# A change to a kernel

A Trainium2 kernel in raw Bass. Each change is traced through the code before it is run; then its result is given, and at the end why.

## The inputs

From the reference program:

~~~python
D_MODEL = 1024
BATCH = 1
SEQ = 256
DEPTH = 2
GRID_W = 64
CTX_LEN = 256
HEAD_DIM = 64
A_HEADS = 8
A_KV_HEADS = 2
ROPE_THETA = 10000.0
Q_BLOCK = 128
B_HEADS = 4
WIN_ROWS_MAX = 8
WIN_COLS = 16
C_CH = 256
C_SHORT = 3
C_POS_BANDS = 16
C_POS_DIM = 2 * C_POS_BANDS + 1
C_FILTER_HIDDEN = 64
C_DECAY_TARGET = 1e-2
C_FAST_DECAY = 0.3
C_SLOW_DECAY = 1.5
A_W = A_HEADS * HEAD_DIM
A_KV_W = A_KV_HEADS * HEAD_DIM
B_W = B_HEADS * HEAD_DIM
MIX_W = A_W + B_W + C_CH
A_Q0 = 0
A_K0 = A_Q0 + A_W
A_V0 = A_K0 + A_KV_W
B_Q0 = A_V0 + A_KV_W
B_K0 = B_Q0 + B_W
B_V0 = B_K0 + B_W
C0 = B_V0 + B_W
PROJ_W = C0 + 3 * C_CH
N_EXPERTS = 64
TOP_K = 8
N_GROUPS = 8
TOPK_GROUPS = 4
EXPERT_HIDDEN = 128
SHARED_HIDDEN = 256
ROUTED_SCALE = 2.5
DN_ALPHA = (2 * DEPTH) ** 0.25
DN_BETA = (8 * DEPTH) ** -0.25
LN_EPS = 1e-6
RMS_EPS = 1e-6
kernel_name = "hybrid_dit_gqa_natten_hyena_moe"
F32 = jnp.float32
~~~

The reference program's inputs, by name, type and shape:

~~~text
x: float32 [1, 256, 1024]
c: float32 [1, 1024]
ctx: float32 [1, 256, 1024]
c_ctx: float32 [1024]
ada_w: float32 [2, 1024, 6144]
ada_b: float32 [2, 6144]
w_in: float32 [2, 1024, 2304]
q_gain: float32 [2, 64]
k_gain: float32 [2, 64]
nat_rpb: float32 [2, 4, 15, 31]
hy_conv_w: float32 [2, 3, 768]
hy_conv_b: float32 [2, 768]
hy_f_w1: float32 [2, 33, 64]
hy_f_b1: float32 [2, 64]
hy_f_w2: float32 [2, 64, 64]
hy_f_b2: float32 [2, 64]
hy_f_w3: float32 [2, 64, 512]
hy_freq: float32 [2, 2, 64]
hy_skip: float32 [2, 256]
w_out: float32 [2, 1024, 1024]
ln1_g: float32 [2, 1024]
ln1_b: float32 [2, 1024]
router_w: float32 [2, 1024, 64]
router_b: float32 [2, 64]
exp_w1: float32 [2, 64, 1024, 128]
exp_w3: float32 [2, 64, 1024, 128]
exp_w2: float32 [2, 64, 128, 1024]
sh_w1: float32 [2, 1024, 256]
sh_w3: float32 [2, 1024, 256]
sh_w2: float32 [2, 256, 1024]
ln2_g: float32 [2, 1024]
ln2_b: float32 [2, 1024]
~~~

## The kernel

This version passes the check below. Parts that the changes do not touch are left out, as marked.

~~~python
import math
from contextlib import ExitStack
import concourse.bass as bass
import numpy as np
from concourse import mybir
F32 = mybir.dt.float32
BF16 = mybir.dt.bfloat16
F32R = mybir.dt.float32r
I32 = mybir.dt.int32
U32 = mybir.dt.uint32
ALU = mybir.AluOpType
ACT = mybir.ActivationFunctionType
AX = mybir.AxisListType
P = 128
DEPTH = 2
D = 1024
KD = D // P
SEQ = 256
# ... lines 19 to 32 left out
POS = 2 * BANDS + 1
FHID = 64
HALF = 512
TILES = 4
STREAMS = ((0, 1), (2, 3))
# ... lines 38 to 121 left out
for _n, _w in (("ident", P), ("cos", 2 * 32), ("sin", 2 * 32), ("iota", SEQ), ("iota_expert", 1), ("key_row", DEPTH * EXPERTS), ("key", DEPTH),
               ("starts", DEPTH * (EXPERTS + 1)),
               ("before8", 64), ("high", TILES), ("low", TOP_K), ("plus", 3), ("pick", 8)):
    CONST[_n] = (_at, _at + _w)
    _at += _w
CONST_W = _at
# ... lines 128 to 133 left out
def constants():
# ... lines 135 to 139 left out
    tab = np.zeros((P, CONST_W), np.float32)
    def put(a, table, name, v):
        a[:, table[name][0]:table[name][1]] = v
    put(tab, CONST, "ident", np.eye(P))
    put(tab, CONST, "cos", np.cos(ang).reshape(2, P, 32).transpose(1, 0, 2).reshape(P, 64))
    put(tab, CONST, "sin", np.sin(ang).reshape(2, P, 32).transpose(1, 0, 2).reshape(P, 64))
    put(tab, CONST, "iota", np.arange(SEQ))
# ... lines 147 to 149 left out
    put(tab, CONST, "key_row", keys.reshape(1, DEPTH * EXPERTS))
    tab[0:EXPERTS, CONST["key"][0]:CONST["key"][1]] = keys.T
    put(tab, CONST, "starts", np.concatenate([strip_starts(l) for l in range(DEPTH)]))
    put(tab, CONST, "iota_expert", np.arange(P)[:, None])
    g = np.arange(GROUPS)
    put(tab, CONST, "before8", (g[None, :] < g[:, None]).reshape(1, 64))
    put(tab, CONST, "high", np.arange(TILES)[None, :] * P * TOP_K + np.arange(P)[:, None] // 16 * 16 * TOP_K)
    put(tab, CONST, "low", np.arange(P)[:, None] % 16 * TOP_K + np.arange(TOP_K)[None, :] + 1)
    for h in (0, 1):
        for w in (0, 1):
            for v in (0, 1):
                tab[32 * (2 * w + h) + v, CONST["pick"][0] + 4 * h + 2 * w + v] = 1.0
    tab[2 * 32:4 * 32, CONST["plus"][0]] = 1.0
    tab[0:2 * 32, CONST["plus"][0] + 2] = 1.0
# ... lines 164 to 188 left out
    return {"tab": tab, "once": once, "dft": dft, "mask": np.ascontiguousarray(mask),
            "pos": np.ascontiguousarray(z), "decay": np.ascontiguousarray(both)}
# ... lines 191 to 226 left out
def plan():
# ... lines 228 to 240 left out
    for l in range(DEPTH):
# ... lines 242 to 255 left out
        for t in range(TILES)[2 if l else 0:]:
# ... lines 257 to 259 left out
        for t in range(TILES):
# ... lines 261 to 272 left out
        for i in range(n + PV_LAG):
# ... lines 274 to 276 left out
            if l == 0 and i in ADA_JOBS:
                jobs.add(("ada", ADA_JOBS.index(i)), "vector")
# ... lines 279 to 305 left out
        jobs.add(("pos", l), "vector")
# ... lines 307 to 319 left out
def last_job(it):
    kind, l = it[0], it[1]
    return {"mixc": ("yh", l, 1), "wo": ("wo", l, TILES - 1, 1),
            "win": (("q", l, TILES - 1), ("kv", l, TILES - 1), ("bqk", l, 3), ("c", l, 3), ("c", l, 5))[it[-1] if kind == "win" else 0]}[kind]
# ... lines 324 to 328 left out
def hybrid_backbone(nc, a, out, scratch):
# ... lines 330 to 334 left out
    with ExitStack() as ctx:
        def sb(name, cols, dt=F32, rows=P):
            return ctx.enter_context(nc.sbuf_tensor(name, [rows, cols], dt))
        def sem(name):
            return ctx.enter_context(nc.semaphore(name))
        X = sb("residual", TILES * D)[:, :].rearrange("p (t d) -> p t d", t=TILES)
        HN = sb("tokens_h", TILES * D)[:, :].rearrange("p (t d) -> p t d", t=TILES)
        HT = sb("features_h", KD * HALF)[:, :].rearrange("p (k t) -> p k t", k=KD)
        QKV = sb("qkv", TILES * D)[:, :].rearrange("p (t d) -> p t d", t=TILES)
        BQK_ = sb("b_qk", 4 * HALF)
# ... lines 345 to 355 left out
        TAB = sb("tab", CONST_W)
        GAIN = sb("gains", DEPTH * 2 * HEAD)[:, :].rearrange("p (l w d) -> p l w d", l=DEPTH, w=2)
        HYC = sb("hyena_columns", DEPTH * 26)[:, :].rearrange("p (l c) -> p l c", l=DEPTH)
# ... lines 359 to 365 left out
        SIL = sb("silu_a", HIDDEN)
        ACTV = sb("expert_act", HIDDEN)
        ACTT = sb("expert_act_T", P)
        CS = sb("cond", KD * 2)[:, :].rearrange("p (k v) -> p k v", k=KD)
        STAT = sb("stats", TILES * 12)[:, :].rearrange("p (t c) -> p t c", t=TILES)
        MV = sb("mean_var", TILES * 2)[:, :].rearrange("p (t c) -> p t c", t=TILES)
# ... lines 372 to 378 left out
        P8 = sb("choice_keys", TILES * 8)[:, :].rearrange("p (t j) -> p t j", t=TILES)
        G16 = sb("gate_parts", 3 * 2 * TOP_K, BF16)[:, :].rearrange("p (w t j) -> p w t j", w=3, t=2)
        G8 = sb("choice_gates", TILES * 8)[:, :].rearrange("p (t j) -> p t j", t=TILES)
        PSB = sb("slot_and_block", 4 * TILES * 8, I32)[:, :].rearrange("p (w c) -> p w c", w=4)
# ... lines 383 to 395 left out
        QN = HN[:, 0:3, :].rearrange("p t d -> p (t d)")[:, 0:4 * 640].rearrange("p (t h d) -> p t h d", t=4, h=10)
        MASK_SB = HN[:, 2, 512:1024].rearrange("p (t c) -> p t c", t=2)
        SQ = HN[:, 3, 0:640].rearrange("p (h d) -> p h d", h=10)
        RP = PT.rearrange("p s c -> p (s c)")[:, 0:640].rearrange("p (w h d) -> p w h d", w=2, h=10)
        P_ = (PB[:, 0, :], PB[:, 1, :], HN[:, 3, 0:HALF], HN[:, 3, HALF:D])
# ... lines 401 to 408 left out
        YSB = HN
        Y_REST = X[:, 0:2, :]
        Y_HIGH = [HN[:, s_, :].bitcast(BF16)[:, 1:2 * D:2] for s_ in (0, 1)]
        Y_MID = [X[:, s_, :].bitcast(BF16)[:, 1:2 * D:2] for s_ in (0, 1)]
        Y_LOW = [HN[:, 2 + s_, :].bitcast(BF16)[:, 0:D] for s_ in (0, 1)]
        RT = CP_[:, 0:12 * 256].rearrange("p (a c) -> p a c", a=12)
        SG = PB.rearrange("p s c -> p (s c)")[:, 0:2 * SHARED].rearrange("p (s c) -> p s c", s=2)
        SAW = MROW.rearrange("p s c -> p (s c)").rearrange("p (t c) -> p t c", t=TILES)
        GROW = KA0[:, :].bitcast(BF16)[:, 0:HALF].rearrange("p (s t) -> p s t", s=2)
        ST = PT.rearrange("p s c -> p (s c)")[:, 0:8 * P].rearrange("p (s h t) -> p s h t", s=4, h=2)
        ONE_S = [HN[:, s_, :].bitcast(BF16)[:, 0:TOP_K * P].rearrange("p (j c) -> p j c", j=TOP_K) for s_ in (0, 1)]
        ONE_B = [[HN[:, s_, :].bitcast(BF16)[:, TOP_K * P:TOP_K * (P + n)].rearrange("p (j c) -> p j c", j=TOP_K) for s_ in (0, 1)] for n in BLOCKS]
        ONE_X = [[HN[:, 2 + s_, :].bitcast(BF16)[:, 0:2 * TOP_K * n].rearrange("p (j w c) -> p j w c", j=TOP_K, w=2)
                  for s_ in (0, 1)] for n in BLOCKS]
        ONE_G = [X[:, g_, :].bitcast(BF16)[:, 0:3 * TOP_K * BLOCKS[1]].rearrange("p (j w c) -> p j w c", j=TOP_K, w=3)
# ... lines 424 to 430 left out
        CSP = [m[:, :].rearrange("p (k v) -> p k v", k=KD // 2) for m in (SIL, ACTT)]
# ... lines 432 to 434 left out
        FW3 = BQK_[0:FHID, 0:D].rearrange("p (l c) -> p l c", l=DEPTH)
        POS_SB = BQK_[0:POS, D:D + SEQ]
        FW1 = BQK_[0:POS, 1280:1280 + DEPTH * FHID].rearrange("p (l c) -> p l c", l=DEPTH)
        FW2 = BQK_[0:FHID, 1408:1408 + DEPTH * FHID].rearrange("p (l c) -> p l c", l=DEPTH)
        FCOL = BQK_[0:FHID, 1536:1536 + DEPTH * 4].rearrange("p (l c) -> p l c", l=DEPTH)
# ... lines 440 to 444 left out
        def const(name):
            return TAB[:, CONST[name][0]:CONST[name][1]]
# ... lines 447 to 455 left out
        def ada_home(at):
            if at < ADA_FRONT:
                return ADAW[:, at % ADA_RING]
            if at % 3 == 2:
                return QKV[:, :, 0:HALF]
            m = (CP_[:, 4 * C_CH:12 * C_CH], item(("mixc", 0))[:, 0:8 * SEQ])[at % 3]
            return m.rearrange("p (j c) -> p j c", j=4)
        def ada_arrived(at):
            if at < ADA_FRONT:
                return ada_in[at % ADA_RING], 16 * (at // ADA_RING + 1)
            return ada_in[at % 3], 16 * (ADA_FRONT // ADA_RING + (at - ADA_FRONT) // 3 + 1)
# ... lines 467 to 481 left out
        PS = [ctx.enter_context(nc.psum_tensor(f"bank{i}", [P, HALF], F32)) for i in range(8)]
# ... lines 483 to 491 left out
        consts_in = sem("consts_in")
        once_in = sem("once_in")
        filt2_in = sem("filter_decay_and_spectrum_in")
        filt_in = sem("filter_tables_in")
        x_in = sem("x_in")
# ... lines 497 to 521 left out
        h_ready = sem("h_ready")
        h_stored = sem("h_stored")
        qn_ready = sem("qk_normed")
        u_ready = sem("hyena_u_ready")
        yf_ready = sem("hyena_product_ready")
        pads_ready = sem("pads_ready")
        sums_inverted = sem("prob_sums_inverted")
        p_ready = sem("probs_ready")
        max_ready = sem("neg_max_ready")
        o_filled = sem("attention_product_done")
        o_read = sem("attention_output_ready")
        counts = sem("choice_then_counts_then_ends_ready")
        onehot = sem("block_then_slot_onehots_ready")
        onehot_b = sem("block_onehots_ready")
        logits = sem("router_logits_ready")
        logits_read = sem("router_logits_read")
        onehot_used = sem("onehots_used")
        list_ready = sem("block_list_ready")
        sg_ready = sem("shared_silu_ready")
        sb_ready = sem("shared_factor_ready")
        sh_ps = sem("shared_products_done")
        sy_read = sem("shared_outputs_read")
        sa_ready = sem("shared_act_ready")
        sw_in = sem("shared_weights_in")
        zeroed = sem("conditions_bias_and_gathered_rows_zeroed")
        gates_ready = sem("choice_gates_ready")
        onehot_g = sem("gate_onehots_ready")
        idx_ready = sem("token_list_ready")
        gathered = [sem(f"choice_gathered{i}") for i in range(4)]
        choice_used = sem("choice_added")
        sums_ready = sem("routed_sums_ready")
        diag_ready = sem("gate_diagonals_ready")
        sum_read = sem("row_sums_read")
        moves = sem("index_waits_passed")
        shared_added = sem("shared_rows_added")
        y_sent = sem("expert_rows_in_dram")
        out_ready = sem("output_ready")
        out_sent = sem("output_sent")
        loop = [{n: sem(f"{n}_{l}") for n in (
            *(f"w13_in{i}" for i in range(RING_X[l])), *(f"w2_in{i}" for i in range(RING_X[l])),
            *(("y_out0", "y_out1", "y_out2", "y_out3") if l < DEPTH - 1 else ("rows_ready", "combined", "y_rest", "y_parts")),
            "x_in0", "x_in1", "x_in2", "x_in3", "indices_copied",
            "xT_ps", "xT_scalar", "xT_vector", "ab_ps", "silu", "act", "actT_ps", "actT", "y_ps", "y_scalar",
            "y_vector")} for l in range(DEPTH)]
        h_dram, y_dram, mod_dram = scratch
        y_rows = y_dram.rearrange("(t p j) d -> t p j d", p=P, j=TOP_K)
        block = ctx.enter_context(nc.Block())
        @block.sync
# ... lines 570 to 586 stand in the diff
                    sp.wait_ge(ada_used, at - ADA_RING + 1)
                elif at >= ADA_FRONT + 3:
                    sp.wait_ge(bank_filled, jobs.filled(("ada", (at - ADA_FRONT - 3) // 2)))
                load(ada_home(at), a["ada_w"][l].rearrange("(p k) (g j c) -> p k g j c", k=KD, g=ADA_GROUPS, j=4)[:, k, G],
                     ada_arrived(at)[0])
            def ring_load(n):
                it = items[n]
                if n >= RING:
                    sp.wait_ge(bank_filled, jobs.filled(last_job(items[n - RING])))
                if n == RING - 1:
                    sp.wait_ge(by_vector, jobs.of[("filK", DEPTH - 1, 1, 1)][2])
                if n >= RING and items[n - RING][0] == "win" and items[n - RING][2] == 4:
                    sp.wait_ge(by_vector, jobs.of[("yh", items[n - RING][1], 1)][2])
                if n >= RING and items[n - RING][0] == "mixc":
                    sp.wait_ge(bias_used, items[n - RING][1] + 1)
                s, kind, dst = ring_in[n % RING], it[0], ring(n)
                if kind == "win":
# ... lines 604 to 607 left out
                    for at, c, n_ in parts:
                        load(d[:, :, at:at + n_], w[:, :, c:c + n_], s, 32 // len(parts))
                elif kind == "mixc":
                    load(dst[:, 0:8 * SEQ], a["dft"], s)
                    load(dst[:, 8 * SEQ:16 * SEQ], a["rpb"][it[1]], s)
                elif kind == "wo":
# ... lines 614 to 616 left out
                    for s_ in (0, 1):
                        load(d[64 * s_:64 * s_ + 64, 0:4, :],
                             w[256 * s_:256 * s_ + 256, cols].rearrange("(c d) n -> d c n", c=4), s, 16)
                    load(d[:, 4:8, :], w[512:1024, cols].rearrange("(c p) n -> p c n", p=P), s, 16)
            def rows_back(l, n):
                full = FULL[l]
                g, j = divmod(2 * n, TOP_K)
                N = l * len(FULL[0]) * TOP_K // 2 + n
                if n >= len(YG):
                    sp.wait_ge(choice_used, N - len(YG) + 1)
                load(YG[N % 4], y_rows[full[g]][:, j:j + 2, :], gathered[N % 4])
            at = 0
            for l in range(DEPTH):
                last = item_at[("wo", l, 1)]
                if l:
                    pairs = len(FULL[l - 1]) * TOP_K // 2
                    sp.wait_ge(y_sent, l)
                    for n in range(pairs):
                        rows_back(l - 1, n)
                        if n in (6, 11):
# ... lines 637 to 645 stand in the diff
                    load(DFT0, a["dft"][:, 0:4 * SEQ], filt2_in)
                    load(ONCE_SB, a["once"], once_in)
                    at = 1
                while at <= last:
                    if l == 0 and items[at] == ("wo", 0, 0):
                        sp.wait_ge(bank_filled, jobs.filled(("yh", 0, 1)))
                        for k in range(ADA_BEFORE_WO):
                            ada_load(ADA_GROUPS, k)
                    ring_load(at)
                    at += 1
                    if l == 0 and at - 1 < ADA_GROUPS:
                        for k in range(KD):
                            ada_load(at - 1, k)
                    if l and items[at - 1][0] == "mixc":
                        sp.wait_ge(logits, l)
                        load(RW, a["router_w"][l].rearrange("(p k) e -> p k e", k=KD), router_in)
                if l == 0:
                    for n in range(ADA_GROUPS, DEPTH * ADA_GROUPS):
                        for k in range(ADA_BEFORE_WO if n == ADA_GROUPS else 0, KD):
                            ada_load(n, k)
                    sp.wait_ge(bank_filled, jobs.filled(("ada", len(ADA_JOBS) - 1)))
                    load(RW, a["router_w"][l].rearrange("(p k) e -> p k e", k=KD), router_in)
                sp.wait_ge(o_filled, pair_base[l] + len(units_of[l]) // 2)
                for m, name in ((0, "sh_w1"), (1, "sh_w3")):
                    load(SW13[:, m], a[name][l].rearrange("(p k) c -> p k c", k=KD), sw_in)
                load(SW2, a["sh_w2"][l].rearrange("(c p) n -> p c n", p=P), sw_in)
                L = loop[l]
                sp.wait_ge(bank_filled, jobs.filled(("wo", l, TILES - 1, 1)))
# ... lines 674 to 676 left out
                def send_w13(slot, e):
                    for m, name in ((0, "exp_w1"), (1, "exp_w3")):
                        load(expert_w13(slot)[:, m], a[name][l][e].rearrange("a (p k) h -> (a p) k h", k=KD), L[f"w13_in{slot}"])
                def send_w2(slot, e):
                    load(expert_w2(slot), a["exp_w2"][l][e].rearrange("a h d -> (a h) d"), L[f"w2_in{slot}"])
# ... lines 682 to 723 left out
            for n in range(2 * len(FULL[-1])):
                t, cols = FULL[-1][n // 2], slice(n % 2 * HALF, (n % 2 + 1) * HALF)
                sp.wait_ge(out_ready, n + 1)
                sp.dma_start(out[(t % 2) * P:(t % 2 + 1) * P, cols], X[:, t, cols]).then_inc(out_sent, 16)
            sp.wait_ge(out_sent, 2 * 16 * len(FULL[-1]))
        @block.tensor
        def _(pe):
            waited = {"scalar": by_scalar, "vector": by_vector}
            def start(name):
                was = jobs.before(name)
                if was:
                    pe.wait_ge(waited[was[0]], was[1])
                return bank(name)
            def read_out(name):
                _, who, n = jobs.of[name]
                pe.wait_ge(waited[who], n)
            def arrived(it):
                n = item_at[it]
                pe.wait_ge(ring_in[n % RING], ring_arrivals(n))
                return item(it)
            def ada(n, k):
                at, l, G = n * KD + k, n // ADA_GROUPS, n % ADA_GROUPS
                if k == 0 and n >= 2:
                    pe.wait_ge(ada_read, n - 1)
# ... lines 748 to 762 stand in the diff
                b = start(("ada", m))
                if first:
                    for j in range(4):
                        row = 12 * l + 4 * G + j
                        pe.matmul(b[32 * j:32 * j + 32, :], ident[:, row:row + 1].to_broadcast([P, 32]), ADAB,
                                  start=True, stop=False)
                for k in (2 * (m % 4), 2 * (m % 4) + 1):
                    at = ADA_FRONT + 2 * m + k % 2
                    pe.wait_ge(*ada_arrived(at))
                    for j in range(4):
                        mm = pe.matmul(b[32 * j:32 * j + 32, :], CSP[k // 4][:, k % 4, :], ada_home(at)[:, j, :],
                                       start=not first and k % 2 == 0, stop=k % 2 == 1)
                mm.then_inc(bank_filled, 1)
            ada_at = [KD]
            def ada_steps(many):
                for _ in range(many):
                    ada(*divmod(ada_at[0], KD))
                    ada_at[0] += 1
            def filter_layer(l, n):
                b = start((("fil1", "fil2")[n], l))
                if n == 0:
                    pe.matmul(b[0:FHID, 0:SEQ], FW1[:, l, :], POS_SB, start=True, stop=True).then_inc(bank_filled, 1)
                else:
                    pe.wait_ge(sin_out, l + 1)
                    pe.matmul(b[0:FHID, 0:SEQ], FW2[:, l, :], FH[l][0:FHID, 2, :], start=True, stop=True).then_inc(bank_filled, 1)
            def filter_rows(l):
                pe.wait_ge(sin_out, DEPTH + l + 1)
                for tt in (0, 1):
                    b = start(("fil3", l, tt))
                    pe.matmul(b[:, :], FH[l][0:FHID, 3, tt * P:(tt + 1) * P], FW3[:, l, :], start=True,
# ... lines 793 to 811 left out
            def stream_T(l, v, kk):
                b = start(("hT", l, 1, v, kk))
                for k in (0, 1):
                    for t in (0, 1):
                        mm = pe.transpose(b[:, (2 * k + t) * P:(2 * k + t + 1) * P], HN[:, 2 * v + t, 2 * kk + k:D:KD], ident)
                mm.then_inc(bank_filled, 1)
            def transposed_h(l, which, t, n):
                pe.wait_ge(h_ready, n)
                for h in (0, 1):
                    b = start(("hT", l, which, t, h))
                    for k in range(4):
                        mm = pe.transpose(b[:, k * P:(k + 1) * P], HN[:, t, 4 * h + k:D:KD], ident)
# ... lines 824 to 830 left out
                        pe.wait_ge(sum_read, 2 * (g - 1))
                    pe.wait_ge(diag_ready, g * TOP_K + j + 1)
                    for h in (0, 1):
                        mm = pe.matmul(SUM[g % 2][h][:, :], DIAG[:, (g * TOP_K + j) % DIAGONALS, :],
                                       YG[N % 4][:, j % 2, h * HALF:(h + 1) * HALF], start=j == 0, stop=j == TOP_K - 1)
                    if j % 2:
                        mm.then_inc(choice_used, 1)
            def keys_values(l, t, w):
                b = start(("kv", l, t))
                for k in range(KD):
                    mm = pe.matmul(b[:, :], HT[:, k, t * P:(t + 1) * P], w[:, k, :], start=k == 0, stop=k == KD - 1)
                mm.then_inc(bank_filled, 1)
            h_count = 0
            for l in range(DEPTH):
                full = FULL[l]
                if l:
# ... lines 847 to 867 stand in the diff
                    for kk in range(4):
                        if v > l and kk == 2:
                            ada(0, KD - 1)
                            columns(0)
                            break
                        stream_T(l, v, kk)
                    if l and v == 0:
                        read_out(("hT", l, 1, 0, 3))
                        pe.wait_ge(sum_read, 2 * (TILES - 1))
                        w = arrived(("win", l, 1)).rearrange("p (k c) -> p k c", k=KD)
                        keys_values(l, 0, w)
                        keys_values(l, 1, w)
                for kk in (2, 3):
                    read_out(("hT", l, 1, l, kk))
                w = arrived(("win", l, 0)).rearrange("p (k c) -> p k c", k=KD)
                for t in full:
# ... lines 884 to 903 left out
                for t in range(TILES)[2 if l else 0:]:
# ... lines 905 to 923 left out
                for t in range(TILES):
                    pe.wait_ge(qn_ready, TILES * l + t + 1)
# ... lines 926 to 967 left out
                for t in range(TILES):
# ... lines 969 to 1041 left out
                    t = full[g]
                    read_out(("hT", l, 2, t, 1))
                    if g == 0:
                        pe.wait_ge(router_in, 16 * (l + 1))
                    for k in range(KD):
                        mm = pe.matmul(O_BANK[1][:, g * EXPERTS:(g + 1) * EXPERTS], HT[:, k, t * P:(t + 1) * P], RW[:, k, :],
                                       start=k == 0, stop=k == KD - 1)
                    if t == full[-1]:
                        mm.then_inc(logits, 1)
                def shared_in(t):
                    b = start(("sh", l, t))
                    for k in range(KD):
                        mm = pe.matmul(b[:, :].rearrange("p (m c) -> p m c", m=2), HT[:, k, t * P:(t + 1) * P],
                                       SW13[:, :, k, :], start=k == 0, stop=k == KD - 1)
                    mm.then_inc(bank_filled, 1)
                for t in full[:-1]:
                    h_count += 1
                    transposed_h(l, 2, t, h_count)
                for g in range(len(full) - 1):
                    route(g)
                pe.wait_ge(sw_in, 48 * (l + 1))
                if l == DEPTH - 1:
                    shared_in(full[0])
                else:
                    for k in range(KD):
                        mm = pe.matmul(O_BANK[0][:, :].rearrange("p (m c) -> p m c", m=2), HT[:, k, 0:P],
                                       SW13[:, :, k, :], start=k == 0, stop=k == KD - 1)
                    mm.then_inc(sh_ps, 1)
                h_count += 1
                transposed_h(l, 2, full[-1], h_count)
                route(len(full) - 1)
                shared_in(full[1])
                M16 = RT[:, 10, :].bitcast(BF16)
                NB16 = RT[:, 11, :].bitcast(BF16)
                pe.wait_ge(tables_ready, TABLES)
                pe.wait_ge(counts, 3 * l + 1)
                b = start(("count", l))
                for g in range(len(full)):
                    pe.matmul(b[0:EXPERTS, 0:1], M16[:, g * EXPERTS:(g + 1) * EXPERTS], table("ones")[:, 0:1],
                              start=g == 0, stop=g == len(full) - 1)
# ... lines 1082 to 1101 left out
                b = start(("pos", l))
# ... lines 1103 to 1144 left out
                if l < DEPTH - 1:
                    for g in range(EARLY):
                        act_transposed(g)
                    for g in range(TILES):
# ... lines 1149 to 1169 left out
                def tokens_T(u, first=False):
                    pe.wait_ge(L[f"x_in{u.slot()}"], u.turn() * 16 + 16)
# ... lines 1172 to 1266 left out
                pe.wait_ge(L["xT_vector"], more + (every + 1))
                pe.wait_ge(L["y_scalar"], more + every)
                pe.wait_ge(L["y_vector"], more + every)
                if not summed:
                    pe.wait_ge(sy_read, 2)
        @block.scalar
        def _(act):
            done = [0]
            steps = [0]
            def filled(name):
                act.wait_ge(bank_filled, jobs.filled(name))
                return bank(name)
            def drained(name, ins):
                done[0] += 1
                assert jobs.of[name][1:] == ("scalar", done[0]), name
                ins.then_inc(by_scalar, 1)
            def copy(dst, src, scale=None):
# ... lines 1284 to 1293 stand in the diff
                    act.wait_ge(modc_picked, 1)
                G = n % ADA_GROUPS
                nc.scalar.activation(MROW[:, n % 2, :], O_BANK[n % 2][:, :], ACT.Identity,
                                     bias=const("plus")[:, G:G + 1]).then_inc(ada_read, 1)
            def columns(l):
                if l:
                    b = filled(("columns", l))
                else:
                    act.wait_ge(modc_picked, 1)
                    b = O_BANK[1]
                last = copy(MODC[:, l].rearrange("p w v k -> p k w v"), b[:, 0:4 * KD].rearrange("p (k w v) -> p k w v", w=2, v=2))
                if l:
                    drained(("columns", l), last)
                else:
                    last.then_inc(modc_ready, 1)
            def sine(l, n):
                act.wait_ge(sin_arg, DEPTH * n + l + 1)
                nc.scalar.activation(FH[l][0:FHID, 2 + n, :], FH[l][0:FHID, 0, :], ACT.Sin).then_inc(sin_out, 1)
            for l in range(DEPTH):
                full = FULL[l]
                first = full[0] * P
                if l == 0:
# ... lines 1316 to 1318 left out
                    ada(0)
# ... lines 1320 to 1329 left out
                if l:
                    act.wait_ge(gates_ready, 1)
                    act.wait_ge(loop[0]["y_ps"], 2 * len(SEQUENCE[0]))
                    for m in range(TILES * TOP_K):
# ... lines 1334 to 1336 left out
                    act.wait_ge(choice_used, TILES * TOP_K // 2)
# ... lines 1338 to 1349 left out
                if l == 0:
                    ada(1)
                for t in range(TILES)[2 if l else 0:]:
                    drained(("kv", l, t), copy(QKV[:, t, 512:1024], filled(("kv", l, t))[:, :]))
                if l == 0:
                    ada(2)
# ... lines 1356 to 1361 left out
                for t in range(TILES):
# ... lines 1363 to 1414 left out
                base = TILES + (l * (TILES + len(FULL[0])))
                for g, t in enumerate(full):
                    act.wait_ge(h_ready, base + g + 1)
                    act.dma_start(h_dram[t * P:(t + 1) * P, :], HN[:, t, :]).then_inc(h_stored, 16)
# ... lines 1419 to 1429 left out
                if l < DEPTH - 1:
                    for i in (0, 1):
                        act.wait_ge(row_sent[i], 64)
                    for g, t in enumerate(full):
# ... lines 1434 to 1441 left out
                        if g < EARLY:
# ... lines 1443 to 1445 left out
                            if g:
                                drained(("sh", l, t), act.nop())
# ... lines 1448 to 1498 left out
        def _(dve):
# ... lines 1500 to 1534 left out
            def moments(tiles):
                for t in tiles:
                    for h in (0, 1):
                        free(dve.bn_stats(out=STAT[:, t, 6 * h:6 * h + 6], in_=X[:, t, h * HALF:(h + 1) * HALF]))
# ... lines 1539 to 1547 left out
            def normalise(tiles, out_):
                moments(tiles)
                for g, t in enumerate(tiles):
                    free(ts(out_[:, t, :], X[:, t, :], MV[:, t, 0:1], RS[:, g:g + 1].bitcast(F32),
                            ALU.subtract, ALU.mult))
                dve.wait_ge(vector_step, steps[0])
            def filter_args(l, n):
# ... lines 1555 to 1559 left out
                drained(name, ts(arg, b[0:FHID, 0:SEQ], FCOL[:, l, 2 * n:2 * n + 1], FCOL[:, l, 2 * n + 1:2 * n + 2],
                                 ALU.add, ALU.mult))
                link(ts(turns_, arg, 1.0 / (2 * math.pi), 12582912.0, ALU.mult, ALU.add))
                link(ts(turns_, turns_, 12582912.0, None, ALU.subtract))
                link(stt(arg, turns_, -6.28125, arg, ALU.mult, ALU.add))
                link(stt(arg, turns_, -(2 * math.pi - 6.28125), arg, ALU.mult, ALU.add))
                ts(arg, arg, 3.1415925, -3.1415925, ALU.min, ALU.max).then_inc(sin_arg, 1)
            def filter_rows(l):
                for t in (0, 1):
                    b = filled(("fil3", l, t))
                    drained(("fil3", l, t), tt(FT[l][:, t, :], b[:, :], DECAY[:, t, :], ALU.mult))
            def filter_sums(l):
                for t in (0, 1):
                    free(tt(FS[l][:, t, 0:C_CH], FT[l][:, t, 0:C_CH], FT[l][:, t, C_CH:2 * C_CH], ALU.add))
                    free(tt(FS[l][:, t, C_CH:2 * C_CH], FT[l][:, t, 0:C_CH], FT[l][:, t, C_CH:2 * C_CH], ALU.subtract))
                dve.wait_ge(vector_step, steps[0])
                dve.nop().then_inc(filt_ready, 1)
            def filter_spectrum(l):
                for m in (0, 1):
# ... lines 1579 to 1597 stand in the diff
                    filter_rows(l)
                for l in range(DEPTH):
                    filter_sums(l)
                for l in range(DEPTH):
                    filter_spectrum(l)
                dve.wait_ge(once_in, 16)
                dve.tensor_copy(TRI[:, :], ONCE_SB).then_inc(tables_ready, 1)
                dve.memset(SHARES[:, :], float(SHARE)).then_inc(tables_ready, 1)
                dve.memset(ACTV[:, :], 0.0).then_inc(tables_ready, 1)
                dve.wait_ge(small_in, 4 * 16)
                link(ts(GAIN[:, :, 0, :], GAIN[:, :, 0, :], HEAD ** -0.5, None, ALU.mult))
            for l in range(DEPTH):
                full = FULL[l]
                ns = len(full) // 2
                lo = full[0] * P
                batches = [full[i:i + len(full) // 2] for i in (0, len(full) // 2)]
                def post_norm(which, tiles):
                    moments(tiles)
                    dve.wait_ge(norm_in, 32 * (2 * l + which))
                    for t in tiles:
                        free(stt(X[:, t, :], X[:, t, :], MV[:, t, 0:1], LNB[:, 0, :], ALU.subtract, ALU.mult))
                    for g, t in enumerate(tiles):
                        dve.wait_ge(vector_step, steps[0] - (len(tiles) - 1))
                        free(stt(X[:, t, :], X[:, t, :], RS[:, g:g + 1].bitcast(F32), LNB[:, 1, :], ALU.mult, ALU.add))
                    dve.wait_ge(vector_step, steps[0])
                def mixed(g):
# ... lines 1624 to 1631 left out
                    def rms():
                        for h in (0, 1):
                            n = step(dve.bn_stats(out=STAT[:, t, 6 * h:6 * h + 6], in_=X[:, t, h * HALF:(h + 1) * HALF]))
# ... lines 1635 to 1644 left out
                    for h in (0, 1):
# ... lines 1646 to 1648 left out
                        n = step(stt(X[:, t, cols], X[:, t, cols], ALPHA, WOT[:, h, :], ALU.mult, ALU.add))
# ... lines 1650 to 1653 left out
                    n = step(stt(X[:, t, :], X[:, t, :], mu, LNB[:, 0, :], ALU.subtract, ALU.mult))
                    yield
                    dve.wait_ge(vector_step, n)
                    n = step(stt(X[:, t, :], X[:, t, :], y, LNB[:, 1, :], ALU.mult, ALU.add))
# ... lines 1658 to 1661 left out
                    n = step(stt(HN[:, t, :], X[:, t, :], mu, MODA[:, 1, v, :], ALU.subtract, ALU.mult))
                    yield
                    dve.wait_ge(vector_step, n)
                    stt(HN[:, t, :], HN[:, t, :], y, MODA[:, 0, v, :], ALU.mult, ALU.add).then_inc(h_ready, 1)
# ... lines 1666 to 1685 left out
                dve.nop().then_inc(pads_ready, 1)
                dve.wait_ge(by_scalar, jobs.of[("kv", l, TILES - 1)][2])
                for t in range(TILES):
                    h0 = 0 if t in full else 8
                    src = QKV[:, t, 0:640].rearrange("p (h d) -> p h d", h=10)[:, h0:10, :]
                    link(tt(SQ[:, h0:10, :], src, src, ALU.mult))
                    link(dve.tensor_reduce(SS[:, 10 * t + h0:10 * t + 10], SQ[:, h0:10, :], AX.X, ALU.add))
# ... lines 1693 to 1696 left out
                for t in range(TILES):
                    h0 = 0 if t in full else 8
                    n = 10 - h0
                    src = QKV[:, t, 0:640].rearrange("p (h d) -> p h d", h=10)
                    rs = RS[:, 10 * t + h0:10 * t + 10].bitcast(F32).unsqueeze(2).to_broadcast([P, n, HEAD])
                    link(tt(SQ[:, h0:10, :], src[:, h0:10, :], rs, ALU.mult))
# ... lines 1703 to 1706 left out
                    if t < 2:
                        link(g)
                        dve.nop().then_inc(qn_ready, 1)
# ... lines 1710 to 1722 left out
                    dve.wait_ge(qn_ready, TILES * l + t + 1)
# ... lines 1724 to 1728 left out
                for f, z in enumerate((*x0, *x1, *us)):
                    def w(i):
                        return HYC[:, l, 3 * f + i:3 * f + i + 1]
                    dve.wait_ge(by_scalar, jobs.of[("c", l, f)][2])
                    link(ts(z, CP[:, f, s0:2, 0:SEQ], w(0), HYC[:, l, 18 + f:19 + f], ALU.mult, ALU.add))
# ... lines 1734 to 1737 left out
                dve.nop().then_inc(u_ready, 1)
# ... lines 1739 to 1752 left out
                def long_conv():
                    for ct in (0, 1):
# ... lines 1755 to 1757 left out
                        link(stt(t1, us[ct], HYC[:, l, 24 + ct:25 + ct], y, ALU.mult, ALU.add))
# ... lines 1759 to 1771 left out
                for i in range(n + PV_LAG):
                    pair = (2 * i, 2 * i + 1) if i < n else ()
                    for u in pair:
# ... lines 1775 to 1782 left out
                        dve.tensor_reduce(NM[:, U % 4:U % 4 + 1], b[:, 0:nk], AX.X, ALU.max, negate=True).then_inc(max_ready, 1)
# ... lines 1784 to 1791 left out
                    if l == 0 and i in ADA_JOBS:
                        m = ADA_JOBS.index(i)
                        G, slot = m // 4, (m // 4 + 1) % 2
                        b = filled(("ada", m))
# ... lines 1796 to 1799 left out
                        if m % 4 == 0:
                            drained(("ada", m), ts(MROW[:, slot, :], b[:, :], const("plus")[:, G:G + 1], None, ALU.add))
                        else:
                            drained(("ada", m), tt(MROW[:, slot, :], MROW[:, slot, :], b[:, :], ALU.add))
                        if m % 4 == 3:
                            dve.nop().then_inc(ada_read, 1)
# ... lines 1806 to 1819 left out
                dve.nop().then_inc(bias_used, 1)
# ... lines 1821 to 1824 left out
                dve.wait_ge(h_ready, TILES + l * (TILES + len(FULL[0])) + len(full))
                dve.nop().then_inc(rows_used, 1)
                W_ = EXPERTS * len(full)
# ... lines 1828 to 1860 left out
                link(dve.tensor_reduce(rank, R(2).rearrange("p (g h) -> p g h", h=8), AX.X, ALU.add))
# ... lines 1862 to 1874 left out
                def gates_of_choices():
                    ws = NT[:, 0:nt]
                    link(dve.tensor_reduce(ws, R3(0), AX.X, ALU.add))
# ... lines 1878 to 1886 left out
                    if l < DEPTH - 1:
                        dve.nop().then_inc(gates_ready, 1)
# ... lines 1889 to 1902 left out
                def shared_act(g, t):
# ... lines 1904 to 1907 left out
                    dve.nop().then_inc(sa_ready, 1)
# ... lines 1909 to 1948 left out
                dve.nop().then_inc(list_ready, 1)
# ... lines 1950 to 1958 left out
                dve.nop().then_inc(list_ready, 1)
                full_at, jump = (R(1)[:, o:o + EXPERTS].unsqueeze(1).to_broadcast([P, nt, EXPERTS]) for o in (0, EXPERTS))
                b = filled(("pos", l))
                pos = b[:, 0:W_].rearrange("p (t e) -> p t e", t=nt)
                link(tt(R3(2), pos, full_at, ALU.is_ge))
                link(tt(R3(2), R3(2), jump, ALU.mult))
                drained(("pos", l), stt(R(2), b[:, 0:W_], 1.0, R(2), ALU.add, ALU.add))
# ... lines 1966 to 2002 left out
                dve.nop().then_inc(idx_ready, 1)
# ... lines 2004 to 2011 left out
                else:
# ... lines 2013 to 2015 left out
                    for g, t in enumerate(full):
                        for h in (0, 1):
# ... lines 2018 to 2025 left out
                            link(stt(X[:, t, cols], X[:, t, cols], ALPHA, PB[:, 1, :], ALU.mult, ALU.add))
# ... lines 2027 to 2094 left out
                if l == DEPTH - 1:
                    dve.wait_ge(modg_in, 32 * (2 * l + 2))
                    dve.wait_ge(norm_in, 32 * (2 * l + 2))
                    def finished(g):
# ... lines 2099 to 2110 left out
                        n = step(stt(X[:, t, :], X[:, t, :], ALPHA, MACC[:, t, :], ALU.mult, ALU.add))
                        yield
                        dve.wait_ge(vector_step, n)
                        for h in (0, 1):
                            n = step(dve.bn_stats(out=STAT[:, t, 6 * h:6 * h + 6], in_=X[:, t, h * HALF:(h + 1) * HALF]))
# ... lines 2116 to 2124 left out
                        for h in (0, 1):
                            cols = slice(h * HALF, (h + 1) * HALF)
                            n = step(stt(X[:, t, cols], X[:, t, cols], mu, LNB[:, 0, cols], ALU.subtract, ALU.mult))
                            yield
                            dve.wait_ge(vector_step, n)
                            stt(X[:, t, cols], X[:, t, cols], y, LNB[:, 1, cols], ALU.mult, ALU.add).then_inc(out_ready, 1)
# ... lines 2131 to 2141 left out
                for batch in ((0, 1), (2,), (3,)):
                    for t in batch:
# ... lines 2144 to 2148 left out
                        link(tt(X[:, t, :], X[:, t, :], MACC[:, t, :], ALU.add))
                    post_norm(2, batch)
                    normalise(batch, HN)
                    for t in batch:
                        dve.nop().then_inc(h_ready, 1)
                dve.nop().then_inc(rows_used, 1)
        @block.gpsimd
        def _(pool):
            def load(dst, src, s):
                pool.dma_start(dst, src).then_inc(s, 16)
            def row(src):
                return src.partition_broadcast(P)
            for h in (0, 1):
                pool.memset(CSP[h], 0.0).then_inc(zeroed, 1)
            pool.memset(ADAB, 0.0).then_inc(zeroed, 1)
            pool.wait_ge(zeroed, 3)
            load(ADAB[0:DEPTH * 12, :], a["ada_b"].rearrange("l (c n) -> (l c) n", n=HALF), small_in)
            load(GAIN[:, :, 0, :], a["q_gain"].partition_broadcast(P), small_in)
            load(GAIN[:, :, 1, :], a["k_gain"].partition_broadcast(P), small_in)
            load(RB, a["router_b"].partition_broadcast(P), small_in)
# ... lines 2169 to 2176 left out
            def shift_scale(l):
                for w in (0, 1):
                    for v in (0, 1):
                        load(MODA[:, w, v, :], part(l, 3 + w, v), moda_in)
            def gates(l, which):
                for v in (0, 1):
                    load(MODG[:, v, :], part(l, 3 * which - 1, v), modg_in)
            def norm_rows(l, which):
                load(LNB[:, 0, :], a[f"ln{which}_g"][l].partition_broadcast(P), norm_in)
                load(LNB[:, 1, :], a[f"ln{which}_b"][l].partition_broadcast(P), norm_in)
            for l in range(DEPTH):
# ... lines 2188 to 2190 left out
                load(MASK_SB, a["mask"], mask_in)
# ... lines 2192 to 2243 left out
                def gather(u, column, copies):
# ... lines 2245 to 2248 left out
                    nc.gpsimd.indirect_dma_start(
                        out=XG[:, v, :], out_offset=None, in_=h_dram,
                        in_offset=bass.IndirectOffsetOnAxis(ap=IDXB[:, v:v + 1].bitcast(U32), axis=0),
                        bounds_check=TILES * P - 1, oob_is_err=False).then_inc(L[f"x_in{v}"], 16)
                def scatter(u, column, copies):
# ... lines 2254 to 2259 left out
                    nc.gpsimd.indirect_dma_start(
                        out=y_dram, out_offset=bass.IndirectOffsetOnAxis(ap=IDYB[:, w:w + 1].bitcast(U32), axis=0),
                        in_=YSB[:, w, :], in_offset=None,
                        bounds_check=TILES * P * TOP_K - 1, oob_is_err=False).then_inc(L[f"y_out{w}"], 16)
# ... lines 2264 to 2295 left out
                pool.nop().then_inc(y_sent, 1)
                for w in range(UNROLL):
                    pool.wait_ge(L[f"x_in{w}"], in_n[w])
# ... lines 2299 to 2301 left out
def kernel(**inputs):
# ... lines 2303 to 2309 left out
    arrays["x"], arrays["ctx"] = x["x"][0], x["ctx"][0]
    arrays["cond"] = np.stack([x["c_ctx"], x["c"][0]], -1).reshape(P, KD, 2)
    taps = columns(x["hy_conv_w"].transpose(0, 1, 2), 6)
    arrays["hyc"] = np.concatenate([taps.transpose(0, 1, 3, 2).reshape(P, L, 18), columns(x["hy_conv_b"], 6),
                                    columns(x["hy_skip"], 2)], -1)
    arrays["f_w1"] = x["hy_f_w1"].transpose(1, 0, 2)
    arrays["f_w2"] = x["hy_f_w2"].transpose(1, 0, 2)
    arrays["f_w3"] = x["hy_f_w3"].transpose(1, 0, 2)
    arrays["f_col"] = np.stack([x["hy_f_b1"], x["hy_freq"][:, 0], x["hy_f_b2"], x["hy_freq"][:, 1]], -1).transpose(1, 0, 2)
# ... lines 2319 to 2332 left out
    scratch = (nc.dram_tensor("scratch_h", (TILES * P, D), F32).ap(),
               nc.dram_tensor("scratch_y", (TILES * P * TOP_K, D), F32).ap(),
# ... lines 2335 to 2338 left out
~~~

## The check

Each version is built for the chip and then run in the instruction-level simulator with its race detector on. The run must end, and the outputs must be finite and agree with the reference within bounds. A version can fail by a data race, a semaphore race, a deadlock, NaN or inf, wrong values, a read of memory that it has not written, or a refusal by the build. The simulator fills memory that was never written with NaN and refuses most reads of bytes that still belong to an earlier tile. The race detector takes semaphore waits and drains, with what follows from them, as order. Queue order serves between TensorE's matmuls and transposes, except in the row-tile case below; on another engine it does not order a compute instruction's write after an earlier compute instruction's read, whatever the distance. It also counts as data races, when nothing orders them, two engines on one PSUM bank and 32-partition quadrant, reads included; two matmuls from different row tiles of one tiling mode into one bank and quadrant; and two Pool instructions in which different Q7 cores both read or both write the same 16 partitions, the cores being counted from each operand's start partition. A wait on an engine's compute instruction covers its earlier compute instructions. Most reads of SBUF or PSUM bytes last written under another tensor's name are refused, padding included.

## Change 1, to the kernel above

~~~diff
--- before.py
+++ after.py
@@ -570,17 +570,10 @@
         def _(sp):
             def load(dst, src, s, inc=16):
                 sp.dma_start(dst, src).then_inc(s, inc)
-            load(TAB[:, :], a["tab"], consts_in)
-            load(CS, a["cond"], consts_in)
-            load(HYC, a["hyc"], consts_in)
-            load(POS_SB, a["pos"], filt_in)
-            load(FW1, a["f_w1"], filt_in)
-            load(FW2, a["f_w2"], filt_in)
-            load(FCOL, a["f_col"], filt_in)
-            load(FW3, a["f_w3"], filt_in)
-            for t in range(TILES):
-                src = a["ctx"] if t < 2 else a["x"]
-                load(X[:, t, :], src[(t % 2) * P:(t % 2 + 1) * P, :], x_in)
+            def stream_load(v):
+                src = (a["ctx"], a["x"])[v]
+                for t in STREAMS[v]:
+                    load(X[:, t, :], src[(t % 2) * P:(t % 2 + 1) * P, :], x_in)
             def ada_load(n, k):
                 at, l, G = n * KD + k, n // ADA_GROUPS, n % ADA_GROUPS
                 if ADA_RING <= at < ADA_FRONT:
@@ -637,9 +630,9 @@
                             ring_load(at)
                             at += 1
                 else:
-                    ada_load(0, 0)
-                    ada_load(0, 1)
-                    for k in range(2, KD):
+                    for k in range(KD):
+                        if k in (2, 3):
+                            stream_load(k - 2)
                         ada_load(0, k)
                     ring_load(0)
                     load(DECAY, a["decay"], filt2_in)
@@ -748,15 +741,15 @@
                 if k == 0 and n == 1:
                     pe.wait_ge(modc_ready, 1)
                 b = O_BANK[n % 2]
-                if k == 0:
+                pe.wait_ge(*ada_arrived(at))
+                if k == KD - 1:
                     pe.wait_ge(small_in, 4 * 16)
                     for j in range(4):
                         row = 12 * l + 4 * G + j
                         pe.matmul(b[32 * j:32 * j + 32, :], ident[:, row:row + 1].to_broadcast([P, 32]), ADAB,
-                                  start=True, stop=False)
-                pe.wait_ge(*ada_arrived(at))
+                                  start=False, stop=False)
                 for j in range(4):
-                    mm = pe.matmul(b[32 * j:32 * j + 32, :], CSP[k // 4][:, k % 4, :], ada_home(at)[:, j, :], start=False, stop=k == KD - 1)
+                    mm = pe.matmul(b[32 * j:32 * j + 32, :], CSP[k // 4][:, k % 4, :], ada_home(at)[:, j, :], start=k == 0, stop=k == KD - 1)
                 mm.then_inc(ada_used, 1)
             def ada_job(m):
                 l, G, first = 1, m // 4, m % 4 == 0
@@ -847,21 +840,21 @@
                     for g in range(TILES):
                         sum_rows(g)
                 if l == 0:
-                    pe.wait_ge(consts_in, 3 * 16)
-                    pe.wait_ge(filt_in, 5 * 16)
-                    filter_layer(0, 0)
-                    filter_layer(1, 0)
+                    pe.wait_ge(consts_in, 2 * 16)
                     pe.wait_ge(silu_c, 2)
                     ada(0, 0)
                     ada(0, 1)
+                    pe.wait_ge(filt_in, 6 * 16)
+                    filter_layer(0, 0)
+                    filter_layer(1, 0)
+                    ada(0, 2)
                     filter_layer(0, 1)
                     filter_layer(1, 1)
-                    ada(0, 2)
                     ada(0, 3)
-                    ada(0, 4)
                 for v in (0, 1):
                     h_count += 2
                     if l == 0 and v == 1:
+                        ada(0, 4)
                         ada(0, 5)
                         ada(0, 6)
                     pe.wait_ge(h_ready, h_count)
@@ -1284,10 +1277,18 @@
                 if scale is None:
                     return nc.scalar.activation(dst, src, ACT.Copy)
                 return nc.scalar.activation(dst, src, ACT.Copy, scale=scale)
-            act.wait_ge(consts_in, 3 * 16)
+            act.dma_start(CS, a["cond"]).then_inc(consts_in, 16)
+            act.dma_start(TAB[:, :], a["tab"]).then_inc(consts_in, 16)
+            act.dma_start(POS_SB, a["pos"]).then_inc(filt_in, 16)
+            act.dma_start(FW1, a["f_w1"]).then_inc(filt_in, 16)
+            act.dma_start(FCOL, a["f_col"]).then_inc(filt_in, 16)
+            act.wait_ge(consts_in, 2 * 16)
             act.wait_ge(zeroed, 2)
             for h in (0, 1):
                 nc.scalar.activation(CSP[h][:, :, 0:2], CS[:, 4 * h:4 * h + 4, :], ACT.Silu).then_inc(silu_c, 1)
+            act.dma_start(FW2, a["f_w2"]).then_inc(filt_in, 16)
+            act.dma_start(FW3, a["f_w3"]).then_inc(filt_in, 16)
+            act.dma_start(HYC, a["hyc"]).then_inc(filt_in, 16)
             def ada(n):
                 act.wait_ge(ada_used, KD * (n + 1))
                 if n == 2:
@@ -1579,19 +1580,17 @@
                     for cs in (0, 1):
                         b = filled(("filK", l, m, cs))
                         drained(("filK", l, m, cs), dve.tensor_copy(KF[:, l, m, cs, :], b[:, 0:C_CH]))
-            dve.wait_ge(consts_in, 3 * 16)
-            dve.wait_ge(filt_in, 5 * 16)
+            dve.wait_ge(consts_in, 2 * 16)
+            dve.wait_ge(filt_in, 6 * 16)
             filter_args(0, 0)
             filter_args(1, 0)
-            dve.wait_ge(x_in, 4 * 16)
-            normalise((0, 1), HN)
-            for t in (0, 1):
-                dve.nop().then_inc(h_ready, 1)
+            for v in (0, 1):
+                dve.wait_ge(x_in, 2 * 16 * (v + 1))
+                normalise(STREAMS[v], HN)
+                for t in STREAMS[v]:
+                    dve.nop().then_inc(h_ready, 1)
             filter_args(0, 1)
             filter_args(1, 1)
-            normalise((2, 3), HN)
-            for t in (2, 3):
-                dve.nop().then_inc(h_ready, 1)
             def filters_and_tables():
                 dve.wait_ge(filt2_in, 2 * 16)
                 for l in range(DEPTH):
~~~

### Trace

1. Hunks in order.
 - SP prologue: the TAB, CS, HYC and filter loads leave SP, and the X loads become `stream_load(v)`, two DMAs per call, all on `x_in`.
 - SP layer-0 branch: `stream_load(0)` goes before `ada_load(0, 2)` and `stream_load(1)` before `ada_load(0, 3)`.
 - PE `ada`: the bias matmuls move from k == 0 to k == KD - 1. The start flag moves to the weight matmuls at k == 0, and `small_in` is now waited at k == 7. Banks are `O_BANK[n % 2]`.
 - PE layer-0 order: `consts_in` becomes 32 and `filt_in` 96. ada(0,0..1) goes before the first filter layer, ada(0,2) between the filter layers, ada(0,3) after them, and ada(0,4) moves to v == 1.
 - ScalarE: issues CS, TAB (`consts_in`), POS_SB, FW1, FCOL, then after the Silu FW2, FW3, HYC (`filt_in`).
 - DVE: waits become 32 and 96. Normalising becomes a loop with `x_in` waits at 32 and then 64, with both trips before the second `filter_args`.

2. `consts_in`. Printed increments: CS 16 and TAB 16, total 32. Printed waits are ACT, PE and DVE, each at 32. Each asks for the full total, so no partial sum can meet one. If a wait for 48 remained in a left-out line it would hang, but none is printed.

3. `filt_in`. POS_SB, FW1, FCOL, FW2, FW3, HYC are six increments of 16, total 96. PE and DVE wait for 6 * 16, again the total. HYC is read by DVE in the convolution taps, after DVE's own wait for 96. PE reads FW1, POS_SB, FW2 and FW3 only after its wait. ACT issues the last three after `act.wait_ge(zeroed, 2)`, and Pool's memsets depend on nothing printed, so there is no cycle. The DMA operands are SBUF and DRAM on an HWDGE queue, which is legal.

4. Is CS landed before Silu reads it? `act.wait_ge(consts_in, 2 * 16)` stands between, and 32 needs both DMAs complete. The CSP zeros come from Pool, and `zeroed` at 2 covers the two CSP memsets, which are first on Pool's queue. The read is ordered.

5. `ada` accumulation for n = 0. At k = 0, j = 0..3 write `b[32*j:32*j+32, :]` with start=True, each clearing one bank and one quadrant. The Trainium skill (PSUM page) puts the zero region at bank × quadrants written, so j = 1 does not clear j = 0. A middle trip, k = 3, uses start=False and adds. At k = 7 four bias matmuls with start=False, stop=False add, then the four weight matmuls with stop=True add, and the last increments `ada_used` to 8. The sum is the old one in another order. For `ident`, TAB is waited on by PE at 32. For ADAB, `small_in` at 64 precedes the bias; Pool issues four printed loads on it. No uncleared bits are left, because k == 0 covers the whole [32, 512] of every quadrant before anything adds.

6. Does another PE write to `O_BANK[0]` fall between k = 0 and k = 7? The filter layers use `start(("fil1", l))`, whose bank comes from the left-out plan, but the old order also put fil2 inside the open ada(0) group, after k = 0 and k = 1. The fil1 jobs now fall inside it too. The bank map is not printed; `O_BANK` is indexed apart from `bank(name)`, so nothing printed shows an overlap. This stays unproved rather than a fault.

7. PE and DVE order for deadlock. PE: ada(0,0), ada(0,1), fil1 twice, ada(0,2), fil2 twice (waiting `sin_out` 1 and 2), ada(0,3), then `h_ready` 2. DVE: filter_args(0,0) and (1,0), then x tiles 0,1, then 2,3, then filter_args(0,1). `sin_out` 1 and 2 need only the first two filter_args. `h_ready` needs x and DVE. filter_args(0,1) needs fil2, which needs no x. On SP, a possible `ada_used` wait at at = 2 (ADA_RING is left out) would need only ada(0,0), which PE runs first. No printed cycle.

8. DVE state across the two trips. `normalise` ends with `dve.wait_ge(vector_step, steps[0])`, so RS[:, 0:2] is free before the second trip rewrites it. HN[:, 2:4] is written earlier than before; PE reads it only after `h_ready` 4. For `filter_args(0,1)`, the `drained` order on vector is fil1 0, fil1 1, fil2 0, fil2 1 as before, since `normalise` shows no `drained`.

9. `x_in`. The increments: SP issues, in order, load X tile 0 (+16), tile 1 (+16), ada_load(0,2), tile 2 (+16), tile 3 (+16), all on the one semaphore. DVE trip v = 0: `dve.wait_ge(x_in, 2 * 16 * (v + 1))` is 32; trip v = 1 is 64. The question is whether 32 means tiles 0 and 1 have landed. For that, tiles 2 and 3 would have to be unable to increment before tiles 0 and 1 finish.

10. What lies between the calls on SP? Only `ada_load(0, 2)`. Its waits are `ada_used` under `ADA_RING <= at`, or `bank_filled` from `ADA_FRONT + 3` on. `ada_used` is raised by PE's ada, which waits on `ada_in`, `silu_c` and `small_in`; none follows from X arriving. So no printed wait holds tiles 2 and 3 until tiles 0 and 1 are complete.

11. Does queue order do it? The Trainium skill (DMA page) says completion is not FIFO per issuing engine, and that two DMAs in flight sharing one semaphore can let an earlier wait pass because the later DMA's engine completions fill the count; HWDGE increments arrive per SDMA engine. So 32 can consist, for example, of 16 from tile 0, 8 from tile 1 and 8 from tile 2. The wait at 32 is then met by different increments, while the previous version waited once for 64, the total.

12. Consequence. `moments` for t = 1 runs `bn_stats` on X[:, 1, :] straight after the wait, so it may read unlanded bytes. The second trip, at 64, is the full count and sound. Elsewhere `gathered[N % 4]`, `ring_in[n % RING]` and `ada_in[...]` have one semaphore per slot. `x_in` has no such split.

13. Weighing. The only printed fault is the ambiguous wait on `x_in` at 32, with four DMAs able to be outstanding on it. It is structural, present on every schedule as a possible mixing of increments, and the detector for semaphore races should name it early in the run. A data race on X tiles 0 and 1 is the same fault seen from the memory side and ranks second. The unseen bank map and any left-out `consts_in` wait are lesser risks. The forecast is a semaphore race at DVE's first `x_in` wait.

Verdict before the run: it fails with a semaphore race (chance of passing: 7 in 100).

### Result

The version failed with a semaphore race.

~~~text
SemaphoreRace: DVE (I-16589) waits for semaphore $104 x_in >= 32, which can be met by SP (I-54) (incremented it to 16), SP (I-55) (incremented it to 32) and also by SP (I-57) (incremented it to 48), SP (I-58) (incremented it to 64): on hardware the wait may pass after either.
~~~

## Trying a fix

Steps 9 to 11 found it: DVE's I-16589, the v = 0 wait `x_in >= 32`, is meant for SP's I-54 and I-55, tiles 0 and 1, but I-57 and I-58, `stream_load(1)`, also count. Each stream needs its own semaphore; holding SP between streams would delay its `ada_load` calls.

~~~diff
--- before.py
+++ after.py
@@ -495,4 +495,5 @@
         filt_in = sem("filter_tables_in")
         x_in = sem("x_in")
+        x1_in = sem("x_in_second_stream")
         ring_in = [sem(f"ring_in{i}") for i in range(RING)]
         bias_used = sem("window_bias_used")
@@ -574,5 +575,5 @@
                 src = (a["ctx"], a["x"])[v]
                 for t in STREAMS[v]:
-                    load(X[:, t, :], src[(t % 2) * P:(t % 2 + 1) * P, :], x_in)
+                    load(X[:, t, :], src[(t % 2) * P:(t % 2 + 1) * P, :], (x_in, x1_in)[v])
             def ada_load(n, k):
                 at, l, G = n * KD + k, n // ADA_GROUPS, n % ADA_GROUPS
@@ -1586,5 +1587,5 @@
             filter_args(1, 0)
             for v in (0, 1):
-                dve.wait_ge(x_in, 2 * 16 * (v + 1))
+                dve.wait_ge((x_in, x1_in)[v], 2 * 16)
                 normalise(STREAMS[v], HN)
                 for t in STREAMS[v]:
~~~

Each semaphore now receives two increments of 16, and its DVE wait asks for 32, the whole total, so no increment of the other stream can stand in. The new risks are one more semaphore against the limit, whose use is partly left out, and a left-out wait for 64 on `x_in`, which would hang. The unprinted bank map and buffer sharing around the earlier normalising could still hide a second fault. A pass is likely. Chance of passing: 85 in 100.

The patched version passed the check.

The pass confirms that a semaphore per stream closes the race, and that the check meets no second fault: the extra semaphore fits, and no left-out line hangs on a wait for 64 on `x_in`. The patched version was not run on a chip. The patch cures the fault: each DVE wait asks for its semaphore's full total. It adds no wait on SP and costs one semaphore; the printed code shows no other place to mend.

## Why change 1 failed

The rule is in the Trainium skill's DMA page: the increments of a DMA arrive engine by engine, and a wait can pass on a later DMA's completions when two in flight share a semaphore. The old `dve.wait_ge(x_in, 4 * 16)` asked for the full total, which protected it.

On hardware the outputs could be wrong: `bn_stats` may read X tiles before they land. The page reports stale reads of this kind on trn2; this kernel was not run there.

The trace in hindsight. The forecast was right. Steps 9 to 11 decided it, and they hold.

Step 6 rested on the left-out bank plan and said so; step 7 named the unprinted `ADA_RING`, and step 10 holds whether or not that wait at `at` = 2 exists. The patched version keeps the `ada` order and the filter order of the change, so its pass settles, for the check, what steps 6 and 7 left to unprinted lines. It also settles the unseen `consts_in` wait of step 13. The stale read of step 12 was not run.

To carry over. When one full-count wait on several DMA loads is split into partial waits, check that every increment which an earlier wait does not count is ordered after that wait, or after all the increments that it does count; otherwise give each group its own semaphore.
